# A change to a kernel

A Trainium2 kernel in raw Bass. Each change is traced through the code before it is run; then its result is given, and at the end why.

## The inputs

From the reference program:

~~~python
D_MODEL = 1024
BATCH = 1
SEQ = 1024
DEPTH = 1
D_MIX = D_MODEL
CONV_WIDTH = D_MIX // 2
CONV_K = 3
RWKV_WIDTH = D_MIX - CONV_WIDTH
RWKV_HEAD = 64
RWKV_HEADS = RWKV_WIDTH // RWKV_HEAD
LORA_DECAY = 64
LORA_ICLR = 64
LORA_GATE = 128
RWKV_COLS = 3 * RWKV_WIDTH + LORA_DECAY + LORA_ICLR + LORA_GATE
IN_COLS = 3 * CONV_WIDTH + RWKV_COLS
N_EXPERTS = 32
TOP_K = 4
D_FF = D_MODEL
SWIGLU_LIMIT = 7.0
SWIGLU_ALPHA = 1.702
EXPERT_BLOCK = 128
RMS_EPS = 1e-5
GN_EPS = 64e-5
kernel_name = "hybrid_shortconv_rwkv7_moe_block"
_drawn_inputs = setup_inputs
def setup_inputs(seed: int = 0) -> dict:
    key = jax.random.key(seed)
    ks = jax.random.split(key, 26)
    f32 = jnp.float32
    L, D, H, N = DEPTH, D_MODEL, RWKV_HEADS, RWKV_HEAD
    def nrm(k, shape, scale):
        return jax.random.normal(k, shape, f32) * scale
    return {
        "x": nrm(ks[0], (BATCH, SEQ, D), 1.0),
        "norm_mix_w": 1.0 + nrm(ks[1], (L, D), 0.02),
        "w_in": nrm(ks[2], (L, D, IN_COLS), D ** -0.5),
        "conv_w": nrm(ks[3], (L, CONV_K, CONV_WIDTH), CONV_K ** -0.5),
        "mu_shift": jax.random.uniform(ks[4], (L, RWKV_COLS), f32, 0.0, 1.0),
        "w0": jax.random.uniform(ks[5], (L, RWKV_WIDTH), f32, -6.0, 1.0),
        "w_decay_up": nrm(ks[6], (L, LORA_DECAY, RWKV_WIDTH), 0.1),
        "a0": nrm(ks[7], (L, RWKV_WIDTH), 0.3),
        "w_iclr_up": nrm(ks[8], (L, LORA_ICLR, RWKV_WIDTH), 0.1),
        "w_gate_up": nrm(ks[9], (L, LORA_GATE, RWKV_WIDTH), LORA_GATE ** -0.5),
        "k_k": 0.85 + nrm(ks[10], (L, RWKV_WIDTH), 0.05),
        "k_a": 1.0 + nrm(ks[11], (L, RWKV_WIDTH), 0.05),
        "r_k": nrm(ks[12], (L, H, N), 0.1),
        "ln_x_w": 1.0 + nrm(ks[13], (L, RWKV_WIDTH), 0.02),
        "ln_x_b": nrm(ks[14], (L, RWKV_WIDTH), 0.02),
        "w_out": nrm(ks[15], (L, D_MIX, D), D_MIX ** -0.5),
        "norm_ffn_w": 1.0 + nrm(ks[16], (L, D), 0.02),
        "router_w": nrm(ks[17], (L, D, N_EXPERTS), D ** -0.5),
        "router_b": nrm(ks[18], (L, N_EXPERTS), 0.01),
        "gu_w": nrm(ks[19], (L, N_EXPERTS, D, 2 * D_FF), D ** -0.5),
        "gu_b": nrm(ks[20], (L, N_EXPERTS, 2 * D_FF), 0.01),
        "dn_w": nrm(ks[21], (L, N_EXPERTS, D_FF, D), D_FF ** -0.5),
        "dn_b": nrm(ks[22], (L, N_EXPERTS, D), 0.01),
        "norm_final_w": 1.0 + nrm(ks[23], (D,), 0.02),
    }
def setup_inputs(seed=0):
    import zlib
    import numpy as np
    out = dict(_drawn_inputs(seed))
    spreads = {}
    factors = {'ln_x_b': 3.048, 'gu_b': 8.0, 'dn_b': 8.0, 'norm_final_w': 2.907}
    for name, (base, spread) in spreads.items():
        noise = np.random.default_rng([zlib.crc32(name.encode()), seed]).standard_normal(out[name].shape)
        drawn = base * np.exp(spread * noise) if base else spread * noise
        out[name] = __import__('jax').numpy.asarray(drawn.astype(out[name].dtype))
    for name, factor in factors.items():
        out[name] = (out[name] * factor).astype(out[name].dtype)
    return out
~~~

## The kernel

This version passes the check below. Parts that the changes do not touch are left out, as marked.

~~~python
import concourse.bass as bass
from concourse import mybir
from contextlib import ExitStack
import math
import numpy as np
FP = mybir.dt.float32
I32 = mybir.dt.int32
ALU = mybir.AluOpType
ACT = mybir.ActivationFunctionType
AX = mybir.AxisListType
P = 128
T = 1024
D = 1024
KT = D // P
TT = T // P
HALF = 512
CONV = 512
RW = 512
RT = RW // P
N = 64
L = 64
NCH = T // L
LORA = 64
E = 32
TOPK = 4
# ... lines 26 to 36 stand in the diff
LIMIT = 7.0
ALPHA = 1.702
LEVELS = [2, 4, 8, 16, 32]
MU, W0, A0, KKW, KAW, RKW, LNW, LNB, CVW = 0, 14, 18, 22, 26, 30, 34, 38, 42
NWM = 54
# ... lines 42 to 49 stand in the diff
    q = np.arange(P)[None, :]
    t = np.arange(L)[None, :]
# ... lines 52 to 57 left out
    def off(b, row, col):
        return (row // b % 2 == 1) & (col // b == row // b - 1)
    c[:, K_M1:K_M1 + L] = off(1, pl, t)
    for n, b in enumerate(LEVELS):
        c[:, K_ME + n * L:K_ME + (n + 1) * L] = off(b, pl, t)
    c[:, K_M1T:K_M1T + L] = off(1, t, pl)
# ... lines 64 to 71 stand in the diff
    def link(self, ins):
        self.n += 1
# ... lines 74 to 80 stand in the diff
            return ctx.enter_context(nc.semaphore(name))
        def sb(name, shape, dt=FP):
            return ctx.enter_context(nc.sbuf_tensor(name, shape, dt))
        arena = sb("arena", [P, 196 * 256])
        def at(kb, *shape):
            n = math.prod(shape)
            o = int(kb * 256)
            v = arena[:, o:o + n]
            if len(shape) == 2:
                v = v.rearrange("p (a b) -> p a b", b=shape[1])
            elif len(shape) == 3:
                v = v.rearrange("p (a b c) -> p a b c", b=shape[1], c=shape[2])
            elif len(shape) == 4:
                v = v.rearrange("p (a b c d) -> p a b c d", b=shape[1], c=shape[2], d=shape[3])
            return v
        ps = ctx.enter_context(nc.psum_tensor("ps", [P, 8, HALF], FP))
# ... lines 97 to 101 left out
        ident = cst[:, K_ID:K_ID + P]
# ... lines 103 to 142 left out
        nw2 = at(168, D)
        rw = at(192, KT, E)
        lg, hot, prod, rk = (at(193 + n * 0.125, E) for n in range(4))
        hots = [at(193.5 + s * 0.125, E) for s in range(2)]
        prod4 = at(195, TOPK, E)
# ... lines 148 to 155 stand in the diff
        topv = sb("topv", [P, TT, TOPK])
        gates = sb("gates", [P, TT, TOPK])
        small = sb("small", [P, 8])
        gneps = sb("gneps", [P, 1])
        spare = sb("spare", [P, 1])
# ... lines 161 to 167 stand in the diff
        size_i = sb("size_i", [P, ROUNDS * E], I32)
        stat2 = sb("stat2", [P, 3, TT])
# ... lines 170 to 189 stand in the diff
        sqj3 = at(68, D)
        GROUP = 2
# ... lines 192 to 226 left out
        two = lambda name: [sem(f"{name}{s}") for s in range(2)]
# ... lines 228 to 232 left out
        s_gm, s_mt, s_tt0 = two("scores_masked"), sem("MT_copied"), two("TT_first")
        s_ac, s_bc = sem("At_copied"), two("BKt_copied")
# ... lines 235 to 237 left out
        s_sa, s_sac, s_sah, s_sn, s_s = sem("SA"), sem("SA_low_copied"), sem("SA_high_copied"), sem("state_product"), two("state")
# ... lines 239 to 241 left out
        s_cvr, s_scr = sem("conv_stage_free"), sem("expert_rows_free")
        s_pe_apart, s_pool_apart = sem("pe_apart"), sem("pool_apart")
        s_pi = sem("post_inputs")
        s_wo = sem("w_out_in")
# ... lines 246 to 254 left out
        s_ls, s_l0 = sem("lists_written"), sem("lists_cleared")
        s_ex2, s_g4, s_flag = sem("gate_shifted"), sem("gate_exp"), sem("flags_ready")
        s_mi = sem("moe_inputs")
        s_wt = [sem(f"expert_w{u}") for u in range(6)]
        s_ig, s_gx, s_is, s_sc = (sem("gather_list_in"), sem("tokens_gathered"), sem("scatter_list_in"),
# ... lines 260 to 266 stand in the diff
        CODE_SHIFT = 32
        NR = 2 + 3 * RT
# ... lines 269 to 280 left out
        def rounds(eng, body):
            body(0)
            eng.wait_ge(s_flag, 1)
            with eng.Fori(1, ROUNDS) as r:
                need = eng.value_load(flags[0:1, bass.ds(r, 1)], min_val=0, max_val=1)
# ... lines 286 to 291 left out
        def _(sp):
            for g in range(4):
                sp.dma_start(xs[:, 2 * g:2 * g + 2, :], x[2 * g * P:2 * (g + 1) * P, :].rearrange("(t p) n -> p t n", p=P)
                             ).then_inc(s_x[g], 16)
                if g == 0:
                    sp.dma_start(cst[:, :], consts_d[:, 0:K_MIX]).then_inc(s_par, 16)
# ... lines 298 to 313 left out
            def stage_bkv(c, s):
                sp.dma_start(BKc[s], BK[:, :, bass.ds(c, 1), :, :].rearrange("p r c k t -> p (r c) k t")
                             ).then_inc(s_st[s], 16)
                sp.dma_start(Vc[s], V[:, :, bass.ds(c * L, L)]).then_inc(s_st[s], 16)
# ... lines 318 to 325 left out
            for i in range(RT):
                sp.dma_start(bonus_in[:, i, :], bonus_d[i]).then_inc(s_pi, 16)
            sp.dma_start(wgate, wgate_d).then_inc(s_pi, 16)
            sp.dma_start(woA, w_out[0:RW, :].rearrange("(k p) n -> p k n", p=P)).then_inc(s_wo, 16)
# ... lines 330 to 340 left out
            sp.wait_ge(s_cvr, RT + 1)
            for i in range(RT):
# ... lines 343 to 348 stand in the diff
            sp.dma_start(rw, router_w.rearrange("(k p) n -> p k n", p=P)).then_inc(s_mi, 16)
            sp.dma_start(rb, router_b).then_inc(s_mi, 16)
            sp.dma_start(nw2, normw_d[0]).then_inc(s_mi, 16)
            for t in range(TT):
# ... lines 353 to 355 left out
                if t:
                    sp.wait_ge(s_xn2, t)
                    sp.dma_start(xn_d[(t - 1) * P:t * P, :], xn2[(t - 1) % 2]).then_inc(s_xw[(t - 1) % 2], 16)
                    sp.dma_start(acc_d[(t - 1) * P:t * P, :], h_sb[:, t - 1, :]).then_inc(s_ai, 16)
# ... lines 360 to 368 stand in the diff
            sp.wait_ge(s_ai, 16 * TT)
            for u in (3, 4, 5):
                sp.dma_start(wslot[u], weights_of(0, u)).then_inc(s_wt[u], 16)
            def expert_weights(lo, r):
                with sp.Fori(lo, E) as e:
                    for u in range(6):
                        n = r * E + e
# ... lines 376 to 383 stand in the diff
                lo, hi = g * GROUP, (g + 1) * GROUP
                sp.dma_start(hf[:, lo:hi, :], acc_d[lo * P:hi * P, :].rearrange("(t p) n -> p t n", p=P)
# ... lines 386 to 391 left out
        @block.gpsimd
        def _(pool):
# ... lines 394 to 404 stand in the diff
                pool.wait_ge(s_cd, 2 * i + 3)
                pool.dma_start(conv_d[bass.ds(i, 1)].rearrange("a p n -> (a p) n"), conv_st[:, 0, :]).then_inc(s_cvo, 16)
                pool.wait_ge(s_cvo, 16 * i + 16)
                pool.sem_inc(s_cvr, 1)
            pool.wait_ge(s_z, 2)
            bd1 = cst[:, K_M1T:K_M1T + L].unsqueeze(1).to_broadcast([P, RT, L])
            i2 = cst[:, K_ID2:K_ID2 + L].unsqueeze(1).to_broadcast([P, RT, L])
            with pool.Fori(0, NCH // 2) as it:
                for s in range(2):
                    pool.wait_ge(s_mt, 2 * it + s + 1)
# ... lines 415 to 420 stand in the diff
            pool.wait_ge(s_s[1], NCH // 2 + 1)
            nc.gpsimd.memset(xg, 0.0)
# ... lines 423 to 429 stand in the diff
                for k in range(TOPK):
                    pool.indirect_dma_start(list_d, bass.IndirectOffsetOnAxis(ap=slot_i[:, t, k:k + 1], axis=0),
                                            entry[:, t, k, :], None).then_inc(s_ls, 16)
            pool.wait_ge(s_ls, 16 * TT * TOPK)
            for k in range(2):
                pool.wait_ge(s_xw[k], 16 * TT // 2)
# ... lines 436 to 454 stand in the diff
                if not free:
                    pool.wait_ge(s_sc, 32 * n)
# ... lines 457 to 467 stand in the diff
                if isinstance(r, int):
                    pool.wait_ge(s_ai, 16 * TT)
# ... lines 470 to 478 left out
            pool.sem_inc(s_md, 1)
        @block.scalar
        def _(act):
# ... lines 482 to 484 left out
            def evacuate_act(t):
                act.wait_ge(s_tr, 2 * t + 1)
                for k in range(4):
                    last = nc.scalar.activation(xnT[:, k, t * P:(t + 1) * P],
                                                ps[:, 4 + 2 * (t % 2), k * P:(k + 1) * P], ACT.Copy,
                                                scale=prm[:, NWM + k:NWM + k + 1])
# ... lines 491 to 515 left out
            def norm_root(i):
                for h in range(2):
                    act.wait_ge(s_pm, norm_products(i) + h + 1)
                    nc.scalar.activation(W8[:, h * HALF:(h + 1) * HALF], ps[:, 6 + h, :], ACT.Sqrt).then_inc(s_nr, 1)
            for i in range(RT):
# ... lines 521 to 524 left out
                for h in range(2):
# ... lines 526 to 528 left out
                    nc.scalar.activation(W1[:, h * HALF:(h + 1) * HALF], ps[:, 6 + h, :], ACT.Sigmoid,
                                         bias=prm[:, W0 + i:W0 + i + 1]).then_inc(s_sg, 1)
                copy_raw(n + 1)
                for h in range(2):
                    act.wait_ge(s_pm, iclr_products(i) + h + 1)
                    nc.scalar.activation(W4[:, h * HALF:(h + 1) * HALF], ps[:, 6 + h, :], ACT.Sigmoid,
                                         bias=prm[:, A0 + i:A0 + i + 1]).then_inc(s_sg, 1)
                act.wait_ge(s_cu, i + 1)
                nc.scalar.activation(W3, W2, ACT.Exp, scale=-KAPPA).then_inc(s_ex, 1)
                nc.scalar.activation(W1, W1, ACT.Exp, scale=-KAPPA).then_inc(s_ex, 1)
                act.wait_ge(s_ex, 3 * i + 1)
                nc.scalar.activation(W2, W2, ACT.Exp, scale=KAPPA).then_inc(s_ex, 1)
# ... lines 541 to 546 left out
            with act.Fori(0, RT) as i:
                for h in range(2):
# ... lines 549 to 553 left out
                    nc.scalar.copy(ccs[:, h * HALF:(h + 1) * HALF], ps[:, ring_pair(NR) + h, :]).then_inc(s_ccp, 1)
            lo, hi = slice(0, N), slice(N, P)
            act.wait_ge(s_z, 2)
            with act.Fori(0, NCH // 2) as it:
                for s in range(2):
# ... lines 559 to 570 left out
                    nc.scalar.copy(MTs[s][hi], gm[hi, :, 1, 0:L]).then_inc(s_mt, 1)
# ... lines 572 to 577 left out
                for s in range(2):
                    b = 4 * s
                    act.wait_ge(s_nv, 2 * it + s + 1)
                    nc.scalar.copy(NVs[s], ps[:, b + 3, 0:RT * L].rearrange("p (r i) -> p r i", i=L)).then_inc(s_nvc, 1)
                for s in range(2):
                    b = 4 * s
                    act.wait_ge(s_ut, 2 * it + s + 1)
                    nc.scalar.copy(UTs[s], ps[:, b + 3, 0:RT * L].rearrange("p (r i) -> p r i", i=L)).then_inc(s_utc, 1)
# ... lines 586 to 598 left out
            for i in range(RT):
# ... lines 600 to 605 left out
                for h in range(2):
                    act.wait_ge(s_vp, 2 * i + h + 1)
                    nc.scalar.activation(gn_sd[i % 2][:, h * HALF:(h + 1) * HALF], ps[:, 4 + h, :], ACT.Ln,
                                         bias=gneps[:, :], scale=1.0 / N).then_inc(s_va, 1)
                act.wait_ge(s_va, 2 * i + 2)
                nc.scalar.activation(gn_sd[i % 2], gn_sd[i % 2], ACT.Exp, scale=-0.5).then_inc(s_sd, 1)
            for t in range(TT + 2):
# ... lines 613 to 623 left out
                if t < TT:
# ... lines 625 to 627 left out
                        act.wait_ge(s_sq2, t)
                    nc.scalar.activation(sqj2, h_sb[:, t, :], ACT.Square, accum_out=stat2[:, 0, t:t + 1]
# ... lines 630 to 654 stand in the diff
                    act.wait_ge(s_x[g], 32)
                    act.wait_ge(s_sq2, TT + t)
# ... lines 657 to 662 left out
        def _(dve):
# ... lines 664 to 673 left out
            for g in range(4):
# ... lines 675 to 680 left out
                for t in (2 * g, 2 * g + 1):
                    if t >= 2:
                        dve.wait_ge(s_tr, 2 * t - 2)
                    nc.vector.tensor_scalar(diag[t % 2], ident, stat[:, 2, t:t + 1], None, ALU.mult).then_inc(s_xn, 1)
# ... lines 685 to 691 left out
            def shift(n, dst, wait=None):
# ... lines 693 to 698 left out
                nc.vector.scalar_tensor_tensor(out=dst, in0=W6, scalar=prm[:, MU + mu:MU + mu + 1], in1=now,
                                               op0=ALU.mult, op1=ALU.add).then_inc(s_pu, 1)
# ... lines 701 to 779 left out
            with dve.Fori(0, NCH // 2) as it:
                cc = Chain(dve, s_cst, it * 2)
                for s in range(2):
# ... lines 783 to 802 left out
                    nc.vector.tensor_tensor(Tst[s], Tst[s], i2, ALU.add).then_inc(s_t[s], 1)
                for l in range(len(LEVELS)):
# ... lines 805 to 810 left out
                    for s in range(2):
                        b = 4 * s
                        if l < 4:
                            dve.wait_ge(s_pe_f[s], 4 * it + l + 1)
                            dve.wait_ge(s_t[s], 5 * it + l + 1)
                            nc.vector.tensor_tensor(Tst[s], ps[:, b + 2, 0:RT * L].rearrange("p (r i) -> p r i", i=L),
                                                    Tst[s], ALU.add).then_inc(s_t[s], 1)
# ... lines 818 to 822 left out
                        nc.vector.tensor_tensor(TTst[s], ps[:, b + 1, 0:RT * L].rearrange("p (r i) -> p r i", i=L),
                                                TTst[s], ALU.add).then_inc(s_tt[s], 1)
                for s in range(2):
# ... lines 826 to 842 left out
                    nc.vector.tensor_tensor(St[1 - s], ps[:, b + 3, 0:RT * L].rearrange("p (r i) -> p r i", i=L),
                                            Sc, ALU.add).then_inc(s_s[s], 1)
            dve.wait_ge(s_pi, 16 * (RT + 2))
            for i in range(RT):
# ... lines 847 to 855 left out
                ch.link(nc.vector.scalar_tensor_tensor(out=y, in0=y, scalar=prm[:, LNB + i:LNB + i + 1],
                                                       in1=bonus_in[:, i, :], op0=ALU.add, op1=ALU.add))
# ... lines 858 to 864 stand in the diff
            def residual(t):
# ... lines 866 to 868 left out
                nc.vector.tensor_tensor(h_sb[:, t, 0:HALF], ps[:, b, :], xres[t % 2][:, 0:HALF], ALU.add)
                nc.vector.tensor_tensor(h_sb[:, t, HALF:D], ps[:, b + 1, :], xres[t % 2][:, HALF:D],
                                        ALU.add).then_inc(s_h, 1)
            def list_slots(u):
                one_hot = hot4[u % 2]
# ... lines 874 to 881 stand in the diff
                ch.link(nc.vector.tensor_tensor(rk, rk, eoff[:, :], ALU.add))
                ch.link(nc.vector.tensor_tensor(prod4, one_hot, rk.unsqueeze(1).to_broadcast([P, TOPK, E]), ALU.mult))
                ch.link(nc.vector.reduce_sum(slot_f[:, :], prod4, AX.X))
                nc.vector.tensor_copy(slot_i[:, u, :], slot_f[:, :]).then_inc(s_slot, 1)
            for t in range(TT + 2):
# ... lines 887 to 890 left out
                if t < TT:
                    dve.wait_ge(s_sq2, t + 1)
                    nc.vector.tensor_scalar(stat2[:, 1, t:t + 1], stat2[:, 0, t:t + 1], 1.0 / D, RMS_EPS,
                                            ALU.mult, ALU.add).then_inc(s_ms2, 1)
# ... lines 895 to 903 left out
                if 1 <= t <= TT:
# ... lines 905 to 907 left out
                    nc.vector.tensor_tensor(lg, ps[:, 6, 0:E], rb, ALU.add).then_inc(s_lgu, 1)
# ... lines 909 to 922 left out
                    nc.vector.tensor_tensor(chosen, chosen, prod, ALU.add).then_inc(s_hot, 1)
# ... lines 924 to 926 left out
            for r in range(ROUNDS):
                ch.link(nc.vector.tensor_scalar(left, seen[:, :], float(-r * C), None, ALU.add))
                ch.link(nc.vector.tensor_scalar(size_f[:, r, :], left, float(SIZES[0]), None, ALU.is_gt))
                for z in SIZES[1:-1]:
                    ch.link(nc.vector.scalar_tensor_tensor(out=size_f[:, r, :], in0=left, scalar=float(z),
                                                           in1=size_f[:, r, :], op0=ALU.is_gt, op1=ALU.add))
# ... lines 933 to 939 stand in the diff
                    for f in range(KT):
                        b = f % 2
                        dve.wait_ge(s_gu, 8 * n + f + 1)
                        nc.vector.tensor_scalar(gt[b], ps[:, b, 0:C], gub[:, bass.ds(e * 16 + 2 * f, 1)], LIMIT,
                                                ALU.add, ALU.min).then_inc(s_g1, 1)
                        nc.vector.tensor_scalar(lt[b], ps[:, b, C:2 * C], gub1[:, bass.ds(e * 16 + 2 * f + 1, 1)],
                                                LIMIT + 1, ALU.add, ALU.min).then_inc(s_gd, 1)
                        dve.wait_ge(s_gd, 8 * n + f + 1)
                        dve.wait_ge(s_gs, 8 * n + f + 1)
                        nc.vector.scalar_tensor_tensor(out=lt[b], in0=lt[b], scalar=1 - LIMIT, in1=sgm[b],
# ... lines 950 to 969 stand in the diff
                nc.vector.tensor_scalar(stat3[:, 1, w], stat3[:, 0, w], 1.0 / D, RMS_EPS, ALU.mult, ALU.add
# ... lines 971 to 977 left out
        def _(pe):
            for _ in range(CODE_SHIFT):
                pe.sem_inc(s_pe_apart, 1)
# ... lines 981 to 1002 left out
            def transpose_x(t):
                pe.wait_ge(s_xn, t + 1)
                for g in range(2):
# ... lines 1006 to 1008 left out
                    for k in range(4):
                        kt = 4 * g + k
# ... lines 1011 to 1035 left out
            for i in range(RT):
# ... lines 1037 to 1039 left out
                for h in range(2):
                    if i:
                        pe.wait_ge(s_nr, 2 * i + h - 1)
                    nc.tensor.matmul(ps[:, 6 + h, :], lora[0:LORA, i * P:(i + 1) * P],
                                     tdwa[0:LORA, h * HALF:(h + 1) * HALF], start=True, stop=True).then_inc(s_pm, 1)
# ... lines 1045 to 1047 left out
                for h in range(2):
                    pe.wait_ge(s_sg, 4 * i + h + 1)
                    nc.tensor.matmul(ps[:, 6 + h, :], lora[LORA:P, i * P:(i + 1) * P],
                                     tdwa[LORA:P, h * HALF:(h + 1) * HALF], start=True, stop=True).then_inc(s_pm, 1)
# ... lines 1052 to 1076 left out
            with pe.Fori(0, NCH // 2) as it:
# ... lines 1078 to 1100 left out
                for l in range(len(LEVELS)):
# ... lines 1102 to 1131 left out
                    for s in range(2):
# ... lines 1133 to 1138 left out
                        pe.sem_inc(s_pe_apart, 1)
# ... lines 1140 to 1148 left out
                for s in range(2):
# ... lines 1150 to 1152 left out
                    pe.sem_inc(s_pe_apart, 1)
# ... lines 1154 to 1160 left out
                for s in range(2):
# ... lines 1162 to 1168 left out
                    pe.sem_inc(s_pe_apart, 1)
# ... lines 1170 to 1214 left out
            for i in range(1, RT):
                variance(i)
# ... lines 1217 to 1223 stand in the diff
                    pe.wait_ge(s_h, t - 1)
                for k in range(2 * RT):
# ... lines 1226 to 1230 left out
            for t in range(TT + 2):
# ... lines 1232 to 1234 left out
                if 0 <= u < TT:
                    pe.wait_ge(s_xn2, u + 1)
                    for g in range(2):
                        if u:
                            pe.wait_ge(s_t2c, 2 * u + g - 1)
                        for k in range(4):
                            kt = 4 * g + k
# ... lines 1242 to 1256 left out
                if t >= 2:
                    u = t - 2
                    pe.wait_ge(s_hot, u + 1)
                    if u:
                        pe.wait_ge(s_rku, u)
# ... lines 1262 to 1342 stand in the diff
def kernel(**a):
    import concourse.bacc as _bacc
    from concourse.bass_utils import run_bass_kernel_spmd as _run
    a = {k: np.asarray(v) for k, v in a.items()}
# ... lines 1347 to 1357 left out
    arrays = {
# ... lines 1359 to 1363 left out
        "normw": np.stack([rep(a["norm_ffn_w"][0]), rep(a["norm_final_w"])]),
        "w_out": a["w_out"][0],
        "router_w": a["router_w"][0],
        "router_b": rep(a["router_b"][0]),
# ... lines 1368 to 1384 stand in the diff
    r = _run(nc, [arrays], core_ids=[0])
    return r.results[0]["out"].reshape(1, T, D)
~~~

## The check

Each version is built for the chip and then run in the instruction-level simulator with its race detector on. The run must end, and the outputs must be finite and agree with the reference within bounds. A version can fail by a data race, a semaphore race, a deadlock, NaN or inf, wrong values, a read of memory that it has not written, or a refusal by the build. The simulator fills memory that was never written with NaN and refuses most reads of bytes that still belong to an earlier tile.

## Change 1, to the kernel above

~~~diff
--- before.py
+++ after.py
@@ -26,11 +26,13 @@
 F = 1024
 C = 160
 REST = C - P
-SIZES = [136, C]
+SIZES = [P, 144, C]
+PIECES = P // REST
+PW = D // PIECES
+ENTRY = 2 + 2 * PIECES
 ROUNDS = -(-T // C)
 LIST = ROUNDS * C
 TRASH = C
-SKIP = 1 << 20
 RMS_EPS = 1e-5
 GN_EPS = 64e-5
 KAPPA = math.exp(-0.5)
@@ -42,8 +44,8 @@
 NPRM = NWM + KT
 K_ID, K_ONES2, K_MG, K_ID2, K_M1, K_ME, K_M1T = 0, 128, 256, 384, 448, 512, 832
 K_MIX = 896
-K_TRI, K_ALL, K_EXP, K_TOK = K_MIX, K_MIX + 128, K_MIX + 256, K_MIX + 288
-NCONST = K_MIX + 288 + TT
+K_TRI, K_ALL, K_EXP = K_MIX, K_MIX + 128, K_MIX + 256
+NCONST = K_MIX + 288
 def constants():
     c = np.zeros((P, NCONST), np.float32)
     p = np.arange(P)[:, None]
@@ -64,8 +66,13 @@
     c[:, K_TRI:K_TRI + P] = p < q
     c[:, K_ALL:K_ALL + P] = 1.0
     c[:, K_EXP:K_EXP + E] = np.arange(E)[None, :]
-    c[:, K_TOK:K_TOK + TT] = np.arange(TT)[None, :] * P + p
     return c
+def entries(row):
+    v = np.zeros(row.shape + (ENTRY,), np.int32)
+    v[..., 0] = row
+    for g in range(PIECES):
+        v[..., 2 + 2 * g] = PIECES * row + g
+    return v
 class Chain:
     def __init__(self, eng, sem, base=0):
         self.eng, self.sem, self.base, self.n = eng, sem, base, 0
@@ -74,7 +81,7 @@
         ins.then_inc(self.sem, 1)
         self.eng.wait_ge(self.sem, self.base + self.n)
 def build(nc, x, w_in_t, prm_d, lora_d, wgate_d, normw_d, w_out, router_w, router_b, gub_d, gu_w, dn_w,
-          dn_b, consts_d, list0_d, out, conv_d, bonus_d, xn_d, acc_d, list_d):
+          dn_b, consts_d, list0_d, entry_d, out, conv_d, bonus_d, xn_d, acc_d, list_d):
     ctx = ExitStack()
     with ctx:
         def sem(name):
@@ -148,8 +155,7 @@
         hot4 = [at(194 + s * 0.5, TOPK, E) for s in range(2)]
         rb = at(193.875, E)
         cst2 = sb("cst2", [P, NCONST - K_MIX])
-        tri, ones, iexp, itok = (cst2[:, a - K_MIX:b - K_MIX] for a, b in (
-            (K_TRI, K_ALL), (K_ALL, K_EXP), (K_EXP, K_TOK), (K_TOK, NCONST)))
+        tri, ones, iexp = (cst2[:, a - K_MIX:b - K_MIX] for a, b in ((K_TRI, K_ALL), (K_ALL, K_EXP), (K_EXP, NCONST)))
         desc = sb("desc", [P, E])
         eoff = sb("eoff", [P, E])
         seen = sb("seen", [P, E])
@@ -161,7 +167,7 @@
         gsum = sb("gsum", [P, TT])
         slot_f = sb("slot_f", [P, TOPK])
         slot_i = sb("slot_i", [P, TT, TOPK], I32)
-        entry = sb("entry", [P, TT, TOPK, 3], I32)
+        entry = sb("entry", [P, TT, TOPK, ENTRY], I32)
         flags = sb("flags", [P, 8], I32)
         size_f = at(194, ROUNDS, E)
         left = at(193.75, E)
@@ -170,20 +176,19 @@
         stat3 = sb("stat3", [P, 3, TT])
         wslot = [at(o, KT, HALF) for o in (0, 16, 32, 64, 80, 96)]
         xg = at(48, D)
-        xg2 = at(52, D)
+        xg2 = at(52, PW)
         xT = at(136, KT, C)
         actT = at(144, KT, C)
-        yT = at(152, KT, C)
+        dnb, dnb2 = at(152, D), at(156, PW)
         Yt = at(160, D)
-        Y2 = at(164, D)[0:REST]
+        Y2 = at(164, PW)
         gub = at(168, E * 2 * KT)
         gub1 = at(170, E * 2 * KT)
         gt, lt, sgm = ([at(172 + 2 * k + s, C) for s in range(2)] for k in range(3))
-        idx_g = sb("idx_g", [P, 3], I32)
-        idx_g2 = sb("idx_g2", [REST, 3], I32)
-        idx_s = sb("idx_s", [P, 3], I32)
-        idx_s2 = sb("idx_s2", [REST, 3], I32)
-        dnb = at(184, E * KT)
+        idx_g = sb("idx_g", [P, 2], I32)
+        idx_g2 = sb("idx_g2", [P, 2], I32)
+        idx_s = sb("idx_s", [P, 2], I32)
+        idx_s2 = sb("idx_s2", [P, 2], I32)
         hf = at(0, TT, D)
         fin = at(32, TT, D)
         nw3 = at(186, D)
@@ -260,7 +265,7 @@
                                   sem("rows_scattered"))
         s_xt, s_xe, s_gu, s_gd, s_g1, s_gs, s_act = (sem("xT"), sem("xT_copied"), sem("gu"), sem("gu_read"), sem("glu"),
                                                      sem("glu_sigmoid"), sem("act_ready"))
-        s_dn, s_dd, s_yt, s_ye, s_l1 = sem("dn"), sem("dn_copied"), sem("y_by_token"), sem("y_rows"), sem("lin")
+        s_dn, s_db, s_yr, s_ye, s_l1 = sem("dn"), sem("dn_bias_in"), sem("y_rows"), sem("dn_read"), sem("lin")
         s_md = sem("experts_done")
         s_fi, s_o, s_out = sem("final_inputs"), sem("out_ready"), two("written")
         s_ai = sem("sums_written")
@@ -343,6 +348,7 @@
                 sp.dma_start(mixT[:, i, :], conv_d[i]).then_inc(s_wo, 16)
             sp.dma_start(woB, w_out[RW:2 * RW, :].rearrange("(k p) n -> p k n", p=P)).then_inc(s_wo, 16)
             sp.dma_start(cst2[:, :], consts_d[:, K_MIX:NCONST]).then_inc(s_wo, 16)
+            sp.dma_start(entry[:, :, :, :], entry_d).then_inc(s_wo, 16)
             for u in range(3):
                 sp.dma_start(wslot[u], weights_of(0, u)).then_inc(s_wt[u], 16)
             sp.wait_ge(s_gp, 2 * RT)
@@ -360,9 +366,15 @@
             sp.wait_ge(s_xn2, TT)
             sp.dma_start(xn_d[(TT - 1) * P:T, :], xn2[(TT - 1) % 2]).then_inc(s_xw[(TT - 1) % 2], 16)
             sp.dma_start(acc_d[(TT - 1) * P:T, :], h_sb[:, TT - 1, :]).then_inc(s_ai, 16)
+            def bias_in(e):
+                row = dn_b[e:e + 1, :] if isinstance(e, int) else dn_b[bass.ds(e, 1), :]
+                sp.dma_start(dnb, row.to_broadcast([P, D])).then_inc(s_db, 16)
+                for g in range(PIECES):
+                    sp.dma_start(dnb2[g * REST:(g + 1) * REST, :],
+                                 row[:, g * PW:(g + 1) * PW].to_broadcast([REST, PW])).then_inc(s_db, 16)
             sp.wait_ge(s_lg, TT)
             sp.dma_start(gub, gub_d).then_inc(s_mi, 16)
-            sp.dma_start(dnb, dn_b).then_inc(s_fi, 16)
+            bias_in(0)
             sp.dma_start(nw3, normw_d[1]).then_inc(s_fi, 16)
             sp.wait_ge(s_xw[0], 16 * TT // 2)
             sp.wait_ge(s_xw[1], 16 * TT // 2)
@@ -376,8 +388,10 @@
                         if u < 4:
                             sp.wait_ge(s_gu, 8 * n + 2 * u - 6)
                         else:
-                            sp.wait_ge(s_dn, 8 * n + 4 * u - 20)
+                            sp.wait_ge(s_dn, 3 * n)
                         sp.dma_start(wslot[u], weights_of(e, u)).then_inc(s_wt[u], 16)
+                    sp.wait_ge(s_ye, 3 * n + 3)
+                    bias_in(e)
             rounds(sp, lambda r: expert_weights(1 if isinstance(r, int) else 0, r))
             sp.wait_ge(s_md, 1)
             for g in range(GROUPS):
@@ -394,11 +408,12 @@
             for ahead in (*s_y, *s_yc, *s_s, s_ccp, s_u, s_cd, s_cvr, s_scr):
                 pool.sem_inc(ahead, 1)
             pool.sem_inc(s_ye, 3)
-            pool.dma_start(list_d, list0_d).then_inc(s_l0, 16)
             nc.gpsimd.memset(praw[:, :, 0:1], 0.0).then_inc(s_pz, 1)
             for i in range(RT):
                 pool.wait_ge(s_bu, i + 1)
                 pool.dma_start(bonus_d[i], bonus_st[:, i % 2, :]).then_inc(s_bo[i % 2], 16)
+                if i == 0:
+                    pool.dma_start(list_d, list0_d).then_inc(s_l0, 16)
             for k in range(2):
                 pool.wait_ge(s_bo[k], 16 * RT // 2)
             with pool.Fori(0, RT) as i:
@@ -415,6 +430,8 @@
                     nc.gpsimd.tensor_tensor(TTst[s], MTs[s], bd1, ALU.mult).then_inc(s_tt0[s], 1)
                     pool.wait_ge(s_tt0[s], 2 * it + 1)
                     nc.gpsimd.tensor_tensor(TTst[s], TTst[s], i2, ALU.add).then_inc(s_tt0[s], 1)
+            xn_pieces = xn_d.rearrange("t (g c) -> (t g) c", g=PIECES)
+            acc_pieces = acc_d.rearrange("t (g c) -> (t g) c", g=PIECES)
             pool.wait_ge(s_l0, 16)
             pool.wait_ge(s_yc[0], NCH // 2 + 1)
             pool.wait_ge(s_yc[1], NCH // 2 + 1)
@@ -423,7 +440,7 @@
             nc.gpsimd.memset(xg2, 0.0).then_inc(s_xz, 1)
             pool.wait_ge(s_xz, 1)
             pool.dma_start(acc_d[T:T + P, :], xg).then_inc(s_l0, 16)
-            pool.dma_start(acc_d[T + P:T + C, :], xg2[0:REST]).then_inc(s_l0, 16)
+            pool.dma_start(acc_pieces[PIECES * (T + P):PIECES * (T + C), :], xg2).then_inc(s_l0, 16)
             pool.wait_ge(s_l0, 3 * 16)
             for t in range(TT):
                 pool.wait_ge(s_slot, t + 1)
@@ -436,19 +453,20 @@
             pool.wait_ge(s_lg, TT)
             def list_in(e, r, big, little, sem_in):
                 o = e * LIST + r * C
-                pool.dma_start(big[:, :], list_d[bass.ds(o, P), :]).then_inc(sem_in, 16)
-                pool.dma_start(little[:, :], list_d[bass.ds(o + P, REST), :]).then_inc(sem_in, 16)
+                pool.dma_start(big[:, :], list_d[bass.ds(o, P), 0:2]).then_inc(sem_in, 16)
+                pool.dma_start(little[:, :], list_d[bass.ds(o + P, REST), 2:ENTRY].rearrange("j (g c) -> g j c", c=2)
+                               ).then_inc(sem_in, 16)
             def gather(e, r, m):
                 pool.wait_ge(s_gx, 32 * m)
                 pool.sem_inc(s_pool_apart, 1)
                 list_in(e, r, idx_g, idx_g2, s_ig)
                 pool.wait_ge(s_ig, 32 * m + 32)
-                pool.wait_ge(s_xt, 4 * m)
+                pool.wait_ge(s_xt, 3 * m)
                 pool.sem_inc(s_pool_apart, 1)
                 pool.indirect_dma_start(xg, None, xn_d, bass.IndirectOffsetOnAxis(ap=idx_g[:, 0:1], axis=0),
                                         bounds_check=T - 1, oob_is_err=False).then_inc(s_gx, 16)
-                pool.indirect_dma_start(xg2[0:REST], None, xn_d, bass.IndirectOffsetOnAxis(ap=idx_g2[:, 0:1], axis=0),
-                                        bounds_check=T - 1, oob_is_err=False).then_inc(s_gx, 16)
+                pool.indirect_dma_start(xg2, None, xn_pieces, bass.IndirectOffsetOnAxis(ap=idx_g2[:, 0:1], axis=0),
+                                        bounds_check=PIECES * T - 1, oob_is_err=False).then_inc(s_gx, 16)
             def rows_out(e, r, free):
                 n = r * E + e
                 gather(e + 1, r, r * (E + 1) + e + 1)
@@ -457,11 +475,11 @@
                     pool.sem_inc(s_scr, 1)
                 list_in(e, r, idx_s, idx_s2, s_is)
                 pool.wait_ge(s_is, 32 * n + 32)
-                pool.wait_ge(s_ye, 4 * n + 7)
+                pool.wait_ge(s_yr, 3 * n + 3)
                 pool.sem_inc(s_pool_apart, 1)
-                pool.indirect_dma_start(acc_d, bass.IndirectOffsetOnAxis(ap=idx_s[:, 1:2], axis=0), Yt, None,
+                pool.indirect_dma_start(acc_d, bass.IndirectOffsetOnAxis(ap=idx_s[:, 0:1], axis=0), Yt, None,
                                         compute_op=ALU.add).then_inc(s_sc, 16)
-                pool.indirect_dma_start(acc_d, bass.IndirectOffsetOnAxis(ap=idx_s2[:, 1:2], axis=0), Y2, None,
+                pool.indirect_dma_start(acc_pieces, bass.IndirectOffsetOnAxis(ap=idx_s2[:, 0:1], axis=0), Y2, None,
                                         compute_op=ALU.add).then_inc(s_sc, 16)
             def expert_rows(r):
                 gather(0, r, r * (E + 1))
@@ -630,25 +648,30 @@
                                          ).then_inc(s_sq2, 1)
                     act.wait_ge(s_ms2, t + 1)
                     nc.scalar.activation(stat2[:, 1, t:t + 1], stat2[:, 1, t:t + 1], ACT.Sqrt).then_inc(s_rt2, 1)
-            act.wait_ge(s_fi, 32)
-            def copy_xT(m, quarters):
-                for q in quarters:
-                    act.wait_ge(s_xt, 4 * m + q + 1)
-                    nc.scalar.copy(xT[:, 2 * q:2 * q + 2, :],
-                                   ps[:, 4 + q % 2, :].rearrange("p (k c) -> p k c", c=2 * P)[:, :, 0:C]
+            gate, gate2 = idx_s[:, 1:2].bitcast(FP), idx_s2[:, 1:2].bitcast(FP)
+            def copy_xT(m):
+                for q in range(2):
+                    act.wait_ge(s_xt, 3 * m + q + 1)
+                    nc.scalar.copy(xT[:, 4 * q:4 * q + 4, 0:P], ps[:, 4 + q, :].rearrange("p (k c) -> p k c", c=P)
                                    ).then_inc(s_xe, 1)
+                act.wait_ge(s_xt, 3 * m + 3)
+                nc.scalar.copy(xT.rearrange("p (g k) c -> p k g c", k=2)[:, :, :, P:C],
+                               ps[:, 7, 0:2 * P].rearrange("p (k g j) -> p k g j", k=2, g=PIECES)).then_inc(s_xe, 1)
             def expert_act(r):
-                copy_xT(r * (E + 1), range(4))
+                copy_xT(r * (E + 1))
                 with act.Fori(0, E) as e:
                     n = r * E + e
                     for f in range(KT):
                         act.wait_ge(s_g1, 8 * n + f + 1)
                         nc.scalar.activation(sgm[f % 2], gt[f % 2], ACT.Sigmoid, scale=ALPHA).then_inc(s_gs, 1)
-                    for d in range(KT):
-                        act.wait_ge(s_dn, 8 * n + d + 1)
-                        nc.scalar.activation(yT[:, d, :], ps[:, 2 + d % 2, 0:C], ACT.Identity,
-                                             bias=dnb[:, bass.ds(e * KT + d, 1)]).then_inc(s_dd, 1)
-                    copy_xT(r * (E + 1) + e + 1, range(4))
+                    copy_xT(r * (E + 1) + e + 1)
+                    act.wait_ge(s_is, 32 * n + 32)
+                    for h in range(2):
+                        act.wait_ge(s_ye, 3 * n + 4 + h)
+                        nc.scalar.activation(Yt[:, h * HALF:(h + 1) * HALF], Yt[:, h * HALF:(h + 1) * HALF], ACT.Copy,
+                                             scale=gate).then_inc(s_yr, 1)
+                    act.wait_ge(s_ye, 3 * n + 6)
+                    nc.scalar.activation(Y2, Y2, ACT.Copy, scale=gate2).then_inc(s_yr, 1)
             rounds(act, expert_act)
             for g in range(GROUPS):
                 for t in range(g * GROUP, (g + 1) * GROUP):
@@ -858,7 +881,7 @@
                 dve.wait_ge(s_gp, 2 * i + 2)
                 nc.vector.tensor_tensor(y[:, 0:HALF], y[:, 0:HALF], ps[:, 6, :], ALU.mult)
                 nc.vector.tensor_tensor(y[:, HALF:T], y[:, HALF:T], ps[:, 7, :], ALU.mult).then_inc(s_mix, 1)
-            dve.wait_ge(s_wo, 16 * (RT + 3))
+            dve.wait_ge(s_wo, 16 * (RT + 4))
             ch.link(nc.vector.memset(seen[:, :], 0.0))
             ch.link(nc.vector.tensor_scalar(desc[:, :], iexp, -1.0, float(E), ALU.mult, ALU.add))
             ch.link(nc.vector.tensor_scalar(eoff[:, :], iexp, float(LIST), None, ALU.mult))
@@ -874,8 +897,8 @@
                 dve.wait_ge(s_g4, u + 1)
                 ch.link(nc.vector.reciprocal(gsum[:, u:u + 1], gsum[:, u:u + 1]))
                 ch.link(nc.vector.tensor_scalar(gates[:, u, :], gates[:, u, :], gsum[:, u:u + 1], None, ALU.mult))
-                nc.vector.tensor_copy(entry[:, u, :, 0:2], itok[:, u:u + 1].unsqueeze(1).to_broadcast([P, TOPK, 2]))
-                nc.vector.tensor_copy(entry[:, u, :, 2:3].bitcast(FP), gates[:, u, :].unsqueeze(2))
+                nc.vector.tensor_copy(entry[:, u, :, :].rearrange("p k (c two) -> p k c two", two=2)[:, :, :, 1].bitcast(FP),
+                                      gates[:, u, :].unsqueeze(2).to_broadcast([P, TOPK, PIECES + 1]))
                 dve.wait_ge(s_rank, u + 1)
                 ch.link(nc.vector.tensor_tensor(rk, ps[:, 7, 0:E], seen[:, :], ALU.add))
                 nc.vector.tensor_tensor(seen[:, :], ps[:, 7, E:2 * E], seen[:, :], ALU.add).then_inc(s_rku, 1)
@@ -933,7 +956,6 @@
             nc.vector.tensor_copy(size_i[:, :], size_f.rearrange("p r e -> p (r e)")).then_inc(s_sz, 1)
             dve.wait_ge(s_mi, 4 * 16)
             ch.link(nc.vector.tensor_scalar(gub1, gub, 1.0, None, ALU.add))
-            gate, gate2 = idx_s[:, 2:3].bitcast(FP), idx_s2[:, 2:3].bitcast(FP)
             def expert_dve(r):
                 with dve.Fori(0, E) as e:
                     n = r * E + e
@@ -950,20 +972,16 @@
                                                        op0=ALU.max, op1=ALU.mult).then_inc(s_l1, 1)
                         dve.wait_ge(s_l1, 8 * n + f + 1)
                         nc.vector.tensor_tensor(actT[:, f, :], lt[b], gt[b], ALU.mult).then_inc(s_act, 1)
-                    for q in range(4):
-                        dve.wait_ge(s_yt, 4 * n + q + 1)
-                        if q == 0:
-                            dve.wait_ge(s_scr, n + 1)
-                            dve.wait_ge(s_is, 32 * n + 32)
-                        half = q // 2
-                        w = slice(half * HALF, (half + 1) * HALF)
-                        if q % 2 == 0:
-                            nc.vector.tensor_scalar(Yt[:, w], ps[:, 6 + half, :], gate, None, ALU.mult).then_inc(s_ye, 1)
-                        else:
-                            nc.vector.tensor_scalar(Y2[:, w], ps[P - REST:P, half, :], gate2, None, ALU.mult
-                                                    ).then_inc(s_ye, 1)
+                    dve.wait_ge(s_scr, n + 1)
+                    dve.wait_ge(s_db, 16 * (PIECES + 1) * (n + 1))
+                    for h in range(2):
+                        w = slice(h * HALF, (h + 1) * HALF)
+                        dve.wait_ge(s_dn, 3 * n + h + 1)
+                        nc.vector.tensor_tensor(Yt[:, w], ps[:, 2 + h, :], dnb[:, w], ALU.add).then_inc(s_ye, 1)
+                    dve.wait_ge(s_dn, 3 * n + 3)
+                    nc.vector.tensor_tensor(Y2, ps[:, 6, 0:PW], dnb2, ALU.add).then_inc(s_ye, 1)
             rounds(dve, expert_dve)
-            dve.wait_ge(s_fi, 32)
+            dve.wait_ge(s_fi, 16)
             for g in range(GROUPS):
                 w = slice(g * GROUP, (g + 1) * GROUP)
                 dve.wait_ge(s_sq2, TT + (g + 1) * GROUP)
@@ -1217,7 +1235,7 @@
                 if i + 1 < RT:
                     centred(i + 1)
                 gate_of(i)
-            pe.wait_ge(s_wo, 16 * (RT + 3))
+            pe.wait_ge(s_wo, 16 * (RT + 4))
             pe.wait_ge(s_mix, RT)
             def out_project(t, h):
                 if t >= 2:
@@ -1262,81 +1280,72 @@
                     nc.tensor.matmul(ps[:, 7, 0:E], tri, hots[u % 2], start=True, stop=True)
                     nc.tensor.matmul(ps[:, 7, E:2 * E], ones, hots[u % 2], start=True, stop=True).then_inc(s_rank, 1)
             pe.wait_ge(s_rku, TT)
-            def transpose_tokens(m, q):
-                for k in range(2):
-                    kt = 2 * q + k
-                    nc.tensor.transpose(ps[:, 4 + q % 2, 2 * k * P:(2 * k + 1) * P], xg[:, kt * P:(kt + 1) * P], ident)
-                    last = nc.tensor.transpose(ps[:, 4 + q % 2, (2 * k + 1) * P:(2 * k + 2) * P],
-                                               xg2[:, kt * P:(kt + 1) * P], ident)
-                last.then_inc(s_xt, 1)
-            def transpose_rows(half):
-                for k in range(4):
-                    last = nc.tensor.transpose(ps[:, 6 + half, k * P:(k + 1) * P], yT[:, 4 * half + k, 0:P], ident)
-                last.then_inc(s_yt, 1)
-                for k in range(4):
-                    last = nc.tensor.transpose(ps[:, half, k * P:(k + 1) * P], yT[:, 4 * half + k, C - P:C], ident)
-                last.then_inc(s_yt, 1)
-            def expert_products(n, m, size):
+            def gate_up(n, m, size):
                 for f in range(KT):
                     u = f // 2
                     if f % 2 == 0:
                         pe.wait_ge(s_wt[u], 16 * n + 16)
-                    if f < 2:
-                        pe.wait_ge(s_ye, 4 * n + 1 + 2 * f)
-                    else:
+                    if f >= 2:
                         pe.wait_ge(s_gd, 8 * n + f - 1)
                     for k in range(2):
                         for kt in range(KT):
-                            if f == 0 and k == 0 and kt in (0, 4, 6):
-                                pe.wait_ge(s_xe, 4 * m - {0: 2, 4: 1, 6: 0}[kt])
+                            if f == 0 and k == 0 and kt in (0, 4):
+                                pe.wait_ge(s_xe, 3 * m + (2 if kt == 0 and size == P else 3))
                             o = f % 2 * 2 * P + k
                             last = nc.tensor.matmul(ps[:, f % 2, k * C:k * C + size],
                                                     wslot[u][:, kt, o:o + 2 * P - 1:2], xT[:, kt, 0:size],
                                                     start=kt == 0, stop=kt == KT - 1)
                     last.then_inc(s_gu, 1)
-                for d in range(KT):
-                    u = 4 + d // 4
-                    if d % 4 == 0:
-                        pe.wait_ge(s_wt[u], 16 * n + 16)
-                    if d >= 2:
-                        pe.wait_ge(s_dd, 8 * n + d - 1)
-                    for ft in range(KT):
-                        if d == 0 and ft in (0, KT - 1):
-                            pe.wait_ge(s_act, 8 * n + (KT if ft else KT - 1))
-                        last = nc.tensor.matmul(ps[:, 2 + d % 2, 0:size], wslot[u][:, ft, d % 4 * P:(d % 4 + 1) * P],
-                                                actT[:, ft, 0:size], start=ft == 0, stop=ft == KT - 1)
-                    last.then_inc(s_dn, 1)
-            def expert_transposes(n, m):
+            def down_half(n, h):
+                pe.wait_ge(s_wt[4 + h], 16 * n + 16)
+                pe.wait_ge(s_ye, 3 * n + 1 + h)
+                for ft in range(KT):
+                    if h == 0 and ft in (0, KT - 1):
+                        pe.wait_ge(s_act, 8 * n + (KT if ft else KT - 1))
+                    last = nc.tensor.matmul(ps[:, 2 + h, :], actT[:, ft, 0:P], wslot[4 + h][:, ft, :],
+                                            start=ft == 0, stop=ft == KT - 1)
+                last.then_inc(s_dn, 1)
+            def down_rest(n):
+                pe.wait_ge(s_ye, 3 * n + 3)
+                for ft in range(KT):
+                    for g in range(PIECES):
+                        last = nc.tensor.matmul(ps[g * REST:(g + 1) * REST, 6, 0:PW], actT[:, ft, P:C],
+                                                wslot[4 + g // 2][:, ft, g % 2 * PW:(g % 2 + 1) * PW],
+                                                start=ft == 0, stop=ft == KT - 1, skip_group_check=True)
+                last.then_inc(s_dn, 1)
+            def transpose_tokens(m):
                 pe.wait_ge(s_gx, 32 * m + 32)
-                transpose_tokens(m, 0)
-                transpose_tokens(m, 1)
-                pe.wait_ge(s_dd, 8 * n + 4)
-                pe.wait_ge(s_ye, 4 * n + 3)
-                transpose_rows(0)
-                pe.wait_ge(s_xe, 4 * m + 2)
-                transpose_tokens(m, 2)
-                transpose_tokens(m, 3)
-                pe.wait_ge(s_dd, 8 * n + 8)
-                transpose_rows(1)
-            def by_size(need, n, m):
-                with pe.If(need > 0):
-                    expert_products(n, m, SIZES[1])
-                with pe.Else():
-                    expert_products(n, m, SIZES[0])
+                for kt in range(KT):
+                    last = nc.tensor.transpose(ps[:, 4 + kt // 4, kt % 4 * P:(kt % 4 + 1) * P], xg[:, kt * P:(kt + 1) * P],
+                                               ident)
+                    if kt % 4 == 3:
+                        last.then_inc(s_xt, 1)
+                for k in range(2):
+                    last = nc.tensor.transpose(ps[:, 7, k * P:(k + 1) * P], xg2[:, k * P:(k + 1) * P], ident)
+                last.then_inc(s_xt, 1)
             def expert_pe(r):
                 pe.wait_ge(s_sz, 1)
-                m = r * (E + 1)
-                pe.wait_ge(s_gx, 32 * m + 32)
-                for q in range(4):
-                    if q >= 2:
-                        pe.wait_ge(s_xe, 4 * m + q - 1)
-                    transpose_tokens(m, q)
+                transpose_tokens(r * (E + 1))
                 with pe.Fori(0, E) as e:
-                    n = r * E + e
+                    n, m = r * E + e, r * (E + 1) + e
                     need = pe.value_load(size_i[0:1, bass.ds(n, 1)], min_val=0, max_val=len(SIZES) - 1)
-                    by_size(need, n, r * (E + 1) + e + 1)
-                    expert_transposes(n, r * (E + 1) + e + 1)
-                pe.wait_ge(s_xe, 4 * (r + 1) * (E + 1))
+                    with pe.If(need > 0):
+                        with pe.If(need > 1):
+                            gate_up(n, m, SIZES[2])
+                        with pe.Else():
+                            gate_up(n, m, SIZES[1])
+                    with pe.Else():
+                        gate_up(n, m, SIZES[0])
+                    down_half(n, 0)
+                    transpose_tokens(m + 1)
+                    down_half(n, 1)
+                    with pe.If(need > 0):
+                        down_rest(n)
+                    with pe.Else():
+                        pe.wait_ge(s_ye, 3 * n + 3)
+                        nc.tensor.matmul(ps[0:REST, 6, 0:REST], actT[:, 0, P:C], ident[:, 0:REST], start=True, stop=True
+                                         ).then_inc(s_dn, 1)
+                pe.wait_ge(s_xe, 3 * (r + 1) * (E + 1))
             rounds(pe, expert_pe)
 IN_TILES = ([3072, 3200] + [1536 + k * 512 + i * P for i in range(4) for k in range(3)]
             + [[512, 1024, 0][k] + i * P for i in range(4) for k in range(3)])
@@ -1368,17 +1377,17 @@
         "gub": np.ascontiguousarray(a["gu_b"][0].reshape(E, KT, P, 2).transpose(2, 0, 1, 3).reshape(P, E * 2 * KT)),
         "gu_w": a["gu_w"][0],
         "dn_w": a["dn_w"][0],
-        "dn_b": np.ascontiguousarray(a["dn_b"][0].reshape(E, KT, P).transpose(2, 0, 1).reshape(P, E * KT)),
+        "dn_b": a["dn_b"][0],
         "consts": constants(),
-        "list0": np.stack([np.full((E + 1) * LIST, SKIP), T + np.arange((E + 1) * LIST) % LIST % C,
-                           np.zeros((E + 1) * LIST)], axis=1).astype(np.int32),
+        "list0": entries(T + np.arange((E + 1) * LIST) % LIST % C),
+        "entry0": np.repeat(entries(np.arange(TT)[None, :] * P + np.arange(P)[:, None])[:, :, None, :], TOPK, axis=2),
     }
     arrays = {k: np.ascontiguousarray(v) for k, v in arrays.items()}
     args = [nc.dram_tensor(n, v.shape, mybir.dt.from_np(v.dtype), kind="ExternalInput").ap()
             for n, v in arrays.items()]
     out = nc.dram_tensor("out", (T, D), FP, kind="ExternalOutput").ap()
     scratch = [("conv_s", (RT, P, T), FP), ("bonus_s", (RT, P, T), FP), ("xn_s", (T, D), FP),
-               ("sum_s", (T + TRASH, D), FP), ("list_s", ((E + 1) * LIST, 3), I32)]
+               ("sum_s", (T + TRASH, D), FP), ("list_s", ((E + 1) * LIST, ENTRY), I32)]
     args.append(out)
     args += [nc.dram_tensor(n, s, d, kind="Internal").ap() for n, s, d in scratch]
     build(nc, *args)
~~~

### Trace

1. Hunks in order.
- Constants: SIZES becomes [128, 144, 160]; PIECES=4, PW=256, ENTRY=10; K_TOK and SKIP go. NCONST-K_MIX=288.
- `entries`: ten int32 per list slot, (row, gate) and four (4·row+g, gate).
- Buffers: xg2 [128,256] at 52, dnb at 152–156, dnb2 at 156–157, Yt at 160–164, Y2 [128,256] at 164–165; yT goes; idx tiles are [128,2].
- Semaphores: s_db and s_yr are new, s_dd and s_yt go. Per expert, s_dn, s_ye, s_yr count 3; per gather, s_xt and s_xe count 3.
- sp: `entry` arrives by DMA on s_wo (RT+4); `bias_in` per expert.
- pool: list0 load moves; the small gather and scatter go through piece views.
- act: three xT copies; the gate scaling of Yt and Y2 in place.
- dve: gates into odd entry columns; bias adds out of banks 2, 3, 6.
- pe: down products by token, `down_rest` over four 32-partition groups of bank 6, or a dummy matmul.
- Host: dn_b by row, list0, entry0.

2. Sizes. `SIZES[1:-1]` is [144], so size_f = (left>128)+(left>144), giving 0, 1 or 2, inside max_val=2. The nested `pe.If` picks 128, 144 or 160. With 128, DVE still reads `ps[:, b, 0:C]`; columns 128–159 and 288–319 are not written by that expert. Is that unwritten PSUM? `residual` reads the whole banks `ps[:, b, :]` and `ps[:, b + 1, :]` filled by `out_project`, whose b line is left out, and the version before already read 136–159 of such banks. A start clears only bits, leaving data readable, as the Trainium skill's PSUM page states. The stale values are finite, clamped above and multiplied by a sigmoid, and each touches its own token row only.

3. Entry layout. entry0: entries([128,8]) → [128,8,10], repeated → [128,8,4,10], matching `entry`. s_wo: woA 1, mixT RT, woB 1, cst2 1, entry 1 = RT+4, as both printed waits say. The gate write selects columns 1, 3, 5, 7, 9: [128,4,5], source broadcast to PIECES+1=5. The pool sends rows only after s_slot, from a later DVE instruction with chained waits between.

4. list_in. big takes columns 0:2. little: `list_d[..., 2:ENTRY]` as g j c is [4,32,2], destination [128,2]. Partition g·32+j gets (4·row_j+g, gate_j). Element order agrees, but the shapes are not identical, unlike the other printed DMAs. Would the build refuse? The Trainium skill does not say what the builder demands; its DMA page does describe copies whose two sides have differently split dims. The destination steps partitions in dim 0 only. It stays a residual risk.

5. Gather limits. Trash rows 1024..1183 exceed T-1; pieces 4096.. exceed 4·1024-1=4095, so both skip. xg and xg2 are memset to zero first. The zero DMA writes acc_pieces 4608:4736, 128 rows, equal to xg2. Scatter pieces reach 4·1184-1, the end of acc_pieces. The big and small lists hold disjoint rows.

6. Transposes. xg2 column block k, transposed into bank 7, gives column k·128+g·32+j for feature tile 2g+k. The copy `xT.rearrange("p (g k) c -> p k g c", k=2)` with P:C receives (k g j): right. Banks 4 and 5 hold tiles 0–3 and 4–7, matching `4 * q`. Bank 7's earlier reader is the `seen` add, closed by `pe.wait_ge(s_rku, TT)`.

7. s_xt/s_xe, m=0: transposes raise s_xt to 3; copies raise s_xe to 3; gate_up waits 2 (kt=0, size 128) and 3 by kt=4. Hence transposes for m=1 come after all three reads of banks 4, 5, 7. m=17: `3 * m + 3`=54, the same relation. Round end: 3·33=99 = 3·(r+1)·(E+1). Gather m waits s_xt 3m, so xg is free.

8. Banks 0 and 1 lose their f<2 wait on s_ye. Does anything cover them? Bank 0 at expert n was last read at f=6 of n-1, bank 1 at f=7. Before it PE passed `pe.wait_ge(s_act, 8 * n + (KT if ft else KT - 1))` for n-1, reaching 8n; the last s_act needs s_l1 and s_gd of f=7. Covered. For n=0 the s_rku wait follows the residual reads on DVE.

9. s_ye starts at 3 from the pool. n=0: down_half waits 1 and 2, rest 3; DVE raises to 6; act waits 4, 5, 6. n=1: PE waits 4, 5, 6, one per bank 2, 3, 6 read. n=31: 94, 95, 96. Each bank's reader precedes its next writer.

10. down_rest. Outputs start at partitions 0, 32, 64, 96, M=32; weights for g are slot 4+g//2, columns g%2·256, so columns g·256..+255 of D. The four accumulation groups interleave in bank 6. Do their starts clear each other? Clearing covers bank × written quadrants, and each group owns one quadrant. The final increment rides the last matmul, and matmuls complete in order. The slots were waited for in both down_half calls.

11. need=0: the dummy writes [32,32] in bank 6 and DVE reads `ps[:, 6, 0:PW]`. The columns were filled earlier by whole-bank use (`ps[:, 6, :]` in the gate multiply). Those rows carry gate 0 to trash rows, and finite × 0 is harmless. actT[:,0,P:C] is always written by DVE.

12. Bias. bias_in raises s_db by 16·5=80; DVE waits 80(n+1). bias_in(n) waits s_ye 3n+3, when DVE has finished reading n-1. Round 0 does expert 0 outside the loop and 1..31 inside; round 1 begins with n=32 and `lo`=0. No later bias DMA can fill an earlier wait, since it needs DVE past that wait. dnb2 partition g·32+j holds piece g: matches bank 6.

13. Is 152–157 KiB free when bias_in(0) runs at `sp.wait_ge(s_lg, TT)`, ahead of the s_xw and s_ai waits? The allocations of lines 103–142 are left out. Those later waits stand before slots 3–5 (64–112). Not decidable further; no printed line shows a clash.

14. Weights. Slots 4 and 5 wait `s_dn, 3 * n`, all three down steps of n-1, including both slots' use in down_rest. Slots 0–3 keep the s_gu wait.

15. Yt handoff. DVE writes after s_scr n+1 (scatter n-1 complete), act scales after s_is and s_ye, pool scatters after `s_yr, 3 * n + 3`. idx_s is reloaded only past that s_yr wait and the s_sc wait, so gate reads are safe. Each operand is legal: one PSUM input per DVE add, a [P,1] scale on ACT.

16. Deadlock? PE transposes of n+1 need gather n+1, at the head of rows_out(n), after rows_out(n-1) ended on s_yr 3n. That needs act n-1, hence DVE n-1, hence down_rest(n-1), all before gate_up(n). ACT's copy of n+1 precedes its scaling of n, and needs down_half(n,0), which needs s_ye 3n+1. No cycle.

17. End. s_fi now receives only nw3, and `dve.wait_ge(s_fi, 16)` agrees; act's removed wait covered the old dnb. The growth of `entry` in SBUF is under 1 KiB. list0 is loaded once, and `s_l0` 16 still precedes the list writes.

18. No printed line yields a fault. The riskiest new accesses are the [4,32,2]-to-[128,2] list DMA and the reuse of 152–157. For ordering, the removed s_ye waits are the sharpest change, closed by the s_act wait in down_half. The forecast is a pass, with a build refusal the main alternative.

Verdict before the run: it passes the check (chance of passing: 72 in 100).

### Result

The version passed the check.

## Why change 1 passed

A near version failed with a semaphore race:

~~~text
SemaphoreRace: PE (I-5506) increments semaphore 244:dn from 8 to 9 and is not ordered after DVE (I-3080)'s wait for it >= 7, which can be met by PE (I-5438) (incremented it to 7) and also by this update: on hardware the wait may pass after either.
~~~

From that version to this one:

~~~diff
--- before.py
+++ after.py
@@ -1343,5 +1343,7 @@
                         down_rest(n)
                     with pe.Else():
-                        pe.sem_inc(s_dn, 1)
+                        pe.wait_ge(s_ye, 3 * n + 3)
+                        nc.tensor.matmul(ps[0:REST, 6, 0:REST], actT[:, 0, P:C], ident[:, 0:REST], start=True, stop=True
+                                         ).then_inc(s_dn, 1)
                 pe.wait_ge(s_xe, 3 * (r + 1) * (E + 1))
             rounds(pe, expert_pe)
~~~

The easiest break is expert's third `s_dn` increment when `need` is 0 and no leftover product runs. DVE counts three per expert (`3 * n + h + 1`, then `3 * n + 3`), so PE must still supply one.

The near version used `pe.sem_inc(s_dn, 1)`. For n = 2 the counts are 7 and 8 from `down_half` and 9 from this line. The message says the 8-to-9 update is not ordered after DVE's wait for >= 7, and that the wait can be met by either increment; nor is the update ordered after the increment to 7 that the wait counts.

The message reports only the missing order; the rule behind it is on the Trainium skill's PSUM page: a sequencer instruction waits only for earlier engine work to be dispatched, so its increment can arrive while those matmuls are in flight. DVE could then read bank 2 early (on a chip: not run).

The passing line hangs the increment on a real matmul, `.then_inc(s_dn, 1)`. Matmuls complete in program order, so 9 follows 7 and 8.

The added `pe.wait_ge(s_ye, 3 * n + 3)` does a different job. At n = 2 it needs 9, which DVE reaches after expert 1's bank 6 add, before its wait for 7. It keeps the dummy matmul off bank 6 while DVE reads it; alone it would not cure the message (not run).

The trace in hindsight. The forecast was right. Step 9 decides the bank hand-over: at n = 1 the waits 4, 5, 6 keep banks 2, 3 and 6 apart, and the dummy obeys the same wait. The riskiest point was only half met: step 10 says matmuls complete in order for `down_rest`, while step 11 checks the dummy's data and never asks why its increment rides a matmul. Step 18 named other places as riskiest. The run settles for the build and simulator the shape doubt of step 4 and the memory doubt of step 13, which rested on left-out lines; step 8's claim for n = 0 also leans on a bank choice not printed.

To carry over. When a branch skips a matmul but must still raise its semaphore, check that the replacement increment is attached to a PE engine instruction rather than issued as a bare `sem_inc`, unless the bare one is ordered after the earlier waits or after the increments that they count. Check separately that the stand-in waits for the last reader of the bank it writes.
